# A change to a kernel

A Trainium2 kernel in raw Bass. Each change is traced through the code before it is run; then its result is given, and at the end why.

## The inputs

From the reference program:

~~~python
D_MODEL = 1024
BATCH = 1
SEQ = 512
DEPTH = 2
N_A = DEPTH // 2
N_B = DEPTH - N_A
RET_HEADS = 4
RET_QK_DIM = D_MODEL // RET_HEADS
RET_V_DIM = 2 * RET_QK_DIM
RET_V_TOTAL = RET_HEADS * RET_V_DIM
RET_CHUNK = 128
A_IN_WIDTH = 2 * D_MODEL + 2 * RET_V_TOTAL
SWA_HEAD_DIM = 64
SWA_Q_HEADS = D_MODEL // SWA_HEAD_DIM
SWA_KV_HEADS = SWA_Q_HEADS // 8
SWA_GROUP = SWA_Q_HEADS // SWA_KV_HEADS
SWA_Q_WIDTH = SWA_Q_HEADS * SWA_HEAD_DIM
KV_WIDTH = SWA_KV_HEADS * SWA_HEAD_DIM
WINDOW = 128
BLOCK = 128
REL_BUCKETS = 32
REL_MAX_DIST = 128
EPS = 1e-6
DEPTH_2 = 1
D_MIX = D_MODEL
MLA_HEADS = 4
MLA_NOPE = 128
MLA_ROPE = 64
MLA_QK = MLA_NOPE + MLA_ROPE
MLA_V = 128
MLA_Q_LORA = 384
MLA_KV_LORA = 256
DIFF_HEADS = 4
DIFF_DQK = 64
DIFF_DV = 2 * DIFF_DQK
IN_MLA = MLA_Q_LORA + MLA_KV_LORA + MLA_ROPE
IN_DIFF_Q = DIFF_HEADS * 2 * DIFF_DQK
IN_DIFF_V = DIFF_HEADS * DIFF_DV
IN_COLS = IN_MLA + 2 * IN_DIFF_Q + IN_DIFF_V
ROPE_THETA = 10000.0
Q_BLOCK = 128
RMS_EPS = 1e-6
def setup_inputs(seed=0):
    out = dict(first_inputs(seed))
    for name, value in second_inputs(seed + 1).items():
        if name != "x":
            out[name + "_2"] = value
    return out
def setup_inputs(seed=0):
    import zlib
    import numpy as np
    out = dict(_drawn_inputs(seed))
    spreads = {}
    factors = {'kv_norm_g': 8.0,
     'k_norm_g': 8.0,
     'b_norm_g': 8.0,
     'b_q_norm_g': 8.0,
     'b_sinks': 6.701,
     'ada_b_2': 4.533,
     'norm1_g_2': 8.0,
     'mla_q_lat_g_2': 22.472,
     'mla_w_q_up_2': 5.953,
     'mla_kv_lat_g_2': 24.598,
     'mla_w_kv_up_2': 3.583,
     'mla_q_g_2': 25.12,
     'mla_k_g_2': 8.0,
     'diff_q_g_2': 64.0,
     'diff_k_g_2': 64.0,
     'diff_lq1_2': 64.0,
     'diff_lk1_2': 64.0,
     'diff_lq2_2': 200.0,
     'diff_lk2_2': 8.0,
     'diff_subln_g_2': 200.0,
     'norm2_g_2': 8.0,
     'peer_w_q_2': 3.006,
     'peer_sub_keys_2': 3.026,
     'peer_u_2': 3.343,
     'peer_v_2': 3.0}
    for name, (base, spread) in spreads.items():
        noise = np.random.default_rng([zlib.crc32(name.encode()), seed]).standard_normal(out[name].shape)
        drawn = base * np.exp(spread * noise) if base else spread * noise
        out[name] = __import__('jax').numpy.asarray(drawn.astype(out[name].dtype))
    for name, factor in factors.items():
        out[name] = (out[name] * factor).astype(out[name].dtype)
    return out
~~~

## The kernel

This version passes the check below. Parts that the changes do not touch are left out, as marked.

~~~python
from collections import namedtuple
from contextlib import ExitStack
import numpy as np
import concourse.bass as bass
from concourse import mybir
F32 = mybir.dt.float32
U32 = mybir.dt.uint32
F32R = mybir.dt.float32r
BF16 = mybir.dt.bfloat16
ALU = mybir.AluOpType
ACT = mybir.ActivationFunctionType
AX = mybir.AxisListType
P = 128
T = 512
NT = T // P
D = 1024
KD = D // P
# ... lines 18 to 21 left out
SWA_H, SWA_D, SWA_KV = 16, 64, 2
SWA_W = 2 * P
MLA_H, NOPE, ROPE = 4, 128, 64
Q_LAT, KV_LAT = 384, 256
DIFF_H = 4
HALF = ROPE // 2
# ... lines 28 to 50 left out
NPIECE = 4
# ... lines 52 to 60 left out
for _name, _n in (("sinks", SWA_H), ("mq_g", ROPE), ("mk_g", ROPE), ("dq_g", ROPE), ("dk_g", ROPE),
                  ("lq1", ROPE), ("lk1", ROPE), ("lq2", ROPE), ("lk2", ROPE)):
# ... lines 63 to 76 left out
def plan_jobs():
# ... lines 78 to 128 left out
    for n in range(6):
        for t in range(NT):
            jobs.add("c_in", n, t)
# ... lines 132 to 179 left out
def plan_headnorms():
# ... lines 181 to 184 left out
    for n, (heads, width) in enumerate(((1, Q_LAT), (1, KV_LAT), (1, ROPE), (8, ROPE), (8, ROPE))):
        units += [(("c_in", n, t), heads, width) for t in range(NT)]
    proj = len(units)
    for t in range(NT):
        units += [(("q_nope", t), MLA_H, NOPE), (("q_rope", t), MLA_H, ROPE)]
    units += [(("k_nope", t), MLA_H, NOPE) for t in range(NT)]
    return units, swa, proj
def network(nc, ins, out, upto=99):
    jobs, att_units = plan_jobs()
    hn_units, HN_SWA, HN_PROJ = plan_headnorms()
    HN_ALL = len(hn_units)
    Piece = namedtuple("Piece", "name src kt kind last")
    pieces = []
    def cut(name, src, width, kt, kind, last=None, count=None):
        n = src.shape[1] // (width * kt)
        return [Piece(name + (p,), src[:, p * kt * width:(p + 1) * kt * width], kt, kind,
                      last if kind == "plain" or p == n - 1 else None) for p in range(n)]
    def mixed(a, b):
        return [x for pair in zip(a, b) for x in pair]
    a_in = [cut(("a_in", n), ins["a_w_in"][n], BANK, 2, "split", ("a_in", n, 3)) for n in range(12)]
    ada_w = [cut(("ada", n), ins["ada_w"][n], BANK, 2, "ada") for n in range(12)]
    b_in = [cut(("b_in", n), ins["b_w_in"][n], BANK, 2, "split", ("b_in", n, NT - 1)) for n in range(4)]
    pieces += a_in[0]
    for n in range(1, 12):
        pieces += mixed(a_in[n], ada_w[n - 1]) if n <= ADA_IN_A else a_in[n]
    for n in range(4):
        pieces += cut(("a_out", n), ins["a_w_out"][n], BANK, 2, "split", ("a_out", n // 2, NT - 1) if n % 2 else None)
    pieces += cut(("kv", 0), ins["w_kv"], 256, 4, "plain", ("kv", NT - 1))
    pieces += b_in[0]
    for n in range(1, 4):
        pieces += mixed(b_in[n], ada_w[ADA_IN_A + n - 1])
    pieces += ada_w[ADA_IN_A + 3]
    for n in range(2):
# ... lines 218 to 224 stand in the diff
    pieces += cut(("kv_up", 0), ins["w_kv_up"], 1024, 1, "plain", ("v_up", NT - 1))
    for n in range(2):
        pieces += cut(("c_out", n), ins["c_w_out"][n], BANK, 2, "split", ("c_out", n, NT - 1))
    for f in range(2 * PEER_H):
        pieces += cut(("pq", f), ins["peer_w_q"][f], P, KD, "plain", ("pqT", f))
# ... lines 230 to 235 stand in the diff
        def sb(name, shape, dt=F32):
            address[name] = (nc.sbuf_base + 31) // 32 * 32
            return ctx.enter_context(nc.sbuf_tensor(name, shape, dt))
        def sem(name):
            return ctx.enter_context(nc.semaphore(name))
        xres = sb("xres", [P, NT, D])
        ring = sb("ring", [P, 3 * NPIECE * PIECE])
        hT = sb("hT", [P, KD, T])
        work = sb("work", [P, 24576])
        tables = sb("tables", [P, 4096])
        tmp = sb("tmp", [P, 2, BANK])
        ysum = sb("ysum", [P, BANK])
        hot_j2 = sb("hot_j2", [P, BANK])
        cols = sb("cols", [P, NCOLS])
        iota = sb("iota", [P, NKEYS])
        consts = sb("consts", [P, NROWS + 2 * NT * HALF + P + 8 * 16])
        rows = consts[:, 0:NROWS]
        ident = sb("ident", [P, P])
        trig = consts[:, NROWS:NROWS + 2 * NT * HALF].rearrange("p (a t d) -> p a t d", a=2, d=HALF)
        ones = consts[:, NROWS + 2 * NT * HALF:NROWS + 2 * NT * HALF + P]
        minus_half = sb("minus_half", [P, 16])
        stat = sb("stat", [P, 4, NT])
        rstat = sb("rstat", [P, 3, 16])
        hstat = sb("hstat", [P, 4, 3, 8])
        modcol = sb("modcol", [P, 6, KD])
        csil = sb("csil", [P, KD])
        lam = sb("lam", [P, 8])
        astat = consts[:, NROWS + 2 * NT * HALF + P:].rearrange("p (a n) -> p a n", n=16)
        ps = ctx.enter_context(nc.psum_tensor("ps", [P, NB, BANK], F32))
        def parts(name, of, at, *dims):
# ... lines 266 to 268 left out
        def W(at, *dims):
            n = int(np.prod(dims))
            v = work[:, at:at + n]
            if len(dims) == 2:
                v = v.rearrange("p (a b) -> p a b", b=dims[1])
            elif len(dims) == 3:
                v = v.rearrange("p (a b c) -> p a b c", b=dims[1], c=dims[2])
            elif len(dims) == 4:
                v = v.rearrange("p (a b c d) -> p a b c d", b=dims[1], c=dims[2], d=dims[3])
            return v
# ... lines 279 to 284 left out
        w_hi = [parts(f"w_hi{q}", "ring", (NPIECE + 2 * q) * PIECE, PIECE) for q in range(NPIECE)]
        w_lo = [parts(f"w_lo{q}", "ring", (NPIECE + 2 * q + 1) * PIECE, PIECE) for q in range(NPIECE)]
        x_hi = parts("x_hi", "hT", 0, KD, T)
        x_lo = {"a": parts("x_lo_a", "xres", 0, KD, T), "b": parts("x_lo_b", "work", 4096, KD, T),
                "c": parts("x_lo_c", "work", 19968, KD, T)}
        o_hi = {"a_out": parts("o_hi_a", "work", 0, RET_K, T), "b_out": parts("o_hi_b", "work", 4096, KD, T),
                "c_out": parts("o_hi_c", "work", 4096, KD, T)}
        o_lo = {"a_out": parts("o_lo_a", "work", 8192, RET_K, T), "b_out": parts("o_lo_b", "work", 8192, KD, T),
                "c_out": parts("o_lo_c", "work", 10240, KD, T)}
        trigA = tables[:, 0:1024].rearrange("p (a t) -> p a t", a=2)
        decay = tables[:, 1024:3072].rearrange("p (h t) -> p h t", h=RET_H)
        causal = tables[:, 3072:3968]
        gates = tables[:, 0:2048].rearrange("p (a d) -> p a d", a=2)
        a_q, a_k = W(0, RET_H, 2, T), W(4096, RET_H, 2, T)
        a_v, a_z = W(8192, NT, 2048), W(16384, NT, 2048)
        a_sT = hT[:, :, :].rearrange("p (b j) t -> p b j t", b=2)
        a_xn = W(8192, NT, D)
        bias_in = W(7296, 784)
        bias_w, bias_hot, bias_mask = bias_in[0:32, 0:16], bias_in[0:32, 16:400], bias_in[0:SWA_H, 400:784]
        b_kvT, b_qT, b_xn, b_qn = W(0, KD, T), W(4096, KD, T), W(16384, NT, D), W(8192, NT, D)
        b_bias = W(12288, SWA_H, SWA_W)
        b_z = W(16384, NT, D)
        b_kv, b_kn, b_kT = W(20480, NT, 256), W(21504, NT, SWA_KV, 2, SWA_D), W(22528, SWA_KV, 2, T)
        b_s = [W(0, SWA_H, SWA_W), W(8192, SWA_H, SWA_W)]
        b_pT = hT[:, :, :].rearrange("p (a b) t -> p (a b t)", b=1)
        c_xn = W(0, NT, D)
        c_ql, c_kvl, c_kpe = W(4096, NT, Q_LAT), W(5632, NT, KV_LAT), W(6656, NT, ROPE)
        c_dq, c_dk, c_dv = W(8192, NT, 512), W(10240, NT, 512), W(12288, NT, 512)
        c_dqr, c_dkr, c_kper = W(0, NT, 512), W(2048, NT, 512), W(7168, NT, 2, ROPE)
        c_qlT, c_kvlT = W(14336, 3, T), W(15872, 2, T)
        c_kpeT, c_qdT, c_kdT = W(16896, 2, T), W(17920, DIFF_H, T), W(19968, DIFF_H, 2, T)
# ... lines 316 to 321 stand in the diff
        d_xn, d_qT, d_s = W(0, NT, D), W(4096, 2, T), W(5120, 4, NT, NKEYS)
        EK = NE * TOPK
        early = [Ranking(
            scr=W(7168, 2 * NE, NKEYS), cand=W(8192, NE, 256), cscr=W(9216, NE, 256), eq=None,
            v=W(11264, 2, NE, TOPK), idxf=W(11392 + b * 2 * EK, 2, NE, TOPK), idx=W(11584, 2, NE, TOPK).bitcast(U32),
            pos=W(11680, 3, EK).bitcast(U32), posf=W(11840 + b * 2 * EK, 2, EK)) for b in range(2)]
        pick_eq = [[ring[:, at:at + EK * TOPK].rearrange("p (k a) -> p k a", a=TOPK)
                    for at in (4096 + (2 * b + a) * EK * TOPK for a in range(2))] for b in range(2)]
        r_sel, r_g, r_sum = W(12288, 2, NE, PEER_H, TOPK), W(13312, NE, PEER_H, TOPK), W(13824, 2, NE * PEER_H)
        late_s = W(14336, 2 * PEER_H, NKEYS)
        keys = W(16384, 2 * PEER_H, NKEYS)
        kept = [hT[:, k, 0:GATHERED * P] for k in range(KD)]
        iT, jT = kept[0][:, 0:P].bitcast(BF16), kept[0][:, P:2 * P].bitcast(BF16)
        gT = [kept[1][:, 0:P].bitcast(BF16), kept[1][:, P:2 * P].bitcast(BF16), kept[2][:, 0:P].bitcast(BF16)]
        r_astage, r_cstage = kept[2][:, P:P + 8], kept[2][:, P + 8:P + 16]
        eidx = kept[3].bitcast(U32)
        late_sel = [kept[3][:, P:2 * P], ident[:]]
        g_kept = kept[4]
        r_a, r_coef = kept[5][:, 0:SLOTS], kept[5][:, SLOTS:2 * SLOTS]
        r_y = tables[:, 0:D]
        late_keep = ring[:, 10240:12288].rearrange("p (f n) -> p f n", n=NKEYS)
        LateRanking = namedtuple("LateRanking", "stage rank g out sum hold")
        def late_places(place):
            def Y(at, *dims):
                n = int(np.prod(dims))
                return place[:, at:at + n].rearrange("p (a b) -> p a b", b=dims[-1]) if len(dims) == 2 else \
                    place[:, at:at + n].rearrange("p (a b c) -> p a b c", b=dims[1], c=dims[2])
            return LateRanking(
                stage=Y(0, 2, NKEYS),
                rank=Ranking(
# ... lines 352 to 357 left out
        spread = [W(0, QKEYS, DT), W(QKEYS * DT, QKEYS, DT)]
        u_ring, v_ring = W(16384, 2, PAIR, KD, P), W(20480, 2, PAIR, D)
# ... lines 360 to 370 left out
        piece_loaded = [sem(f"piece_loaded{s}") for s in range(NPIECE)]
# ... lines 372 to 480 left out
        def raw(*name):
            c = place[name]
            n = pieces[c].src.shape[1]
            at = c % NPIECE * PIECE
            return ring[:, at:at + n].rearrange("p (k c) -> p k c", k=pieces[c].kt)
        def arrived(eng, *name):
            c = place[name]
            eng.wait_ge(piece_loaded[c % NPIECE], 16 * (c // NPIECE + 1))
        def high_low(*name):
            q = split_at[name]
            n = splits[q].src.shape[1]
            return [v[q % NPIECE][:, 0:n].rearrange("p (k c) -> p k c", k=splits[q].kt) for v in (w_hi, w_lo)]
        def used(eng, piece):
            if piece.last is None:
# ... lines 495 to 501 left out
        def _(sp):
            for t in range(NT):
                sp.dma_start(xres[:, t, :], ins["x"][t * P:(t + 1) * P, :]).then_inc(x_loaded[t], 16)
                if t == 0:
                    sp.dma_start(ident[:], ins["ident"]).then_inc(const_loaded, 16)
                    sp.dma_start(cols[:], ins["cols"]).then_inc(const_loaded, 16)
            for c, piece in enumerate(pieces):
                name = piece.name
                if name == ("a_in", 1, 0):
                    sp.dma_start(trigA, ins["trig_a"]).then_inc(ret_loaded, 16)
                    sp.dma_start(decay, ins["decay"]).then_inc(ret_loaded, 16)
                if c >= NPIECE:
                    before = pieces[c - NPIECE]
                    if before.kind == "ada":
                        sp.wait_ge(ada_step, KD * before.name[1] + 2 * before.name[2] + 2)
                    elif before.kind == "split":
                        sp.wait_ge(w_split, split_at[before.name] + 1)
                    else:
                        full(sp, *before.last)
                at = c % NPIECE * PIECE
                sp.dma_start(ring[:, at:at + piece.src.shape[1]], piece.src).then_inc(piece_loaded[c % NPIECE], 16)
                if name == ("pq", 0, 0):
                    full(sp, "c_out", 1, NT - 1)
                    sp.dma_start(keys[:], ins["sub_keys"].rearrange("p (a n) -> p a n", n=NKEYS)).then_inc(keys_loaded, 16)
                if name == ("a_out", 0, 3):
                    drained(sp, "ret_s", RET_H - 1, NT - 1)
                    sp.dma_start(gates, ins["gate_b"]).then_inc(gate_bias, 16)
                    full(sp, "a_in", 11, 3)
                    for t in range(NT):
                        sp.dma_start(xres[:, t, :], ins["x"][t * P:(t + 1) * P, :]).then_inc(x_again, 16)
            full(sp, "peer_s", 2 * PEER_H - 1)
            u_rows = ins["u_steps"].rearrange("n p c -> p n c")
            v_rows = ins["peer_v"].rearrange("(i n) d -> i n d", i=NKEYS)
# ... lines 535 to 556 left out
        def _(pe):
            opened = [0]
            def start(*key):
                assert jobs.number[key] == opened[0], key
                opened[0] += 1
                b, use = jobs(*key)
                if use:
                    pe.wait_ge(bank_free[b], use)
                return ps[:, b, :]
            def end(mm, *key):
                mm.then_inc(bank_full[jobs(*key)[0]], 1)
            def transposes(key, src, ready=None):
                o = start(*key)
                for t in range(NT):
                    s = src(t)
                    if ready is not None:
                        ready(t)
                    mm = pe.transpose(o[0:s.shape[1], t * P:(t + 1) * P], s, ident[:])
                end(mm, *key)
            def stream_transposes(name, xn, n):
                def one(k, t):
                    mm = pe.transpose(ps[:, jobs(name, k)[0], t * P:(t + 1) * P], xn[:, t, k * P:(k + 1) * P], ident[:])
                    if t == NT - 1:
                        end(mm, name, k)
# ... lines 581 to 589 left out
            def project(keys_, names, x, tokens, width, tile_major=0, ready=None, first=True, last=True):
                os = [start(*key) if first else ps[:, jobs(*key)[0], :] for key in keys_]
                steps, k = [], 0
                for name in names:
                    steps.append((name, range(k, k + splits[split_at[name]].kt)))
                    k += len(steps[-1][1])
                major = len(steps) - tile_major
                def one(i, name, ks):
                    whi, wlo = high_low(*name)
                    for k in ks:
                        if ready is not None and i == 0:
                            pe.wait_ge(x_low, ready + k + 1)
                        kw = k - ks[0]
                        for n, (a, b) in enumerate(((0, 0), (0, 1), (1, 0))):
# ... lines 604 to 612 left out
                for name, ks in steps[:major]:
                    pe.wait_ge(w_split, split_at[name] + 1)
                    for i in range(4):
                        mm = one(i, name, ks)
                        if last and name == names[-1]:
                            end(mm, *keys_[i])
                    if name in counted:
                        mm.then_inc(w_used, 1)
                for name, ks in steps[major:]:
                    pe.wait_ge(w_split, split_at[name] + 1)
                for i in range(4) if tile_major else ():
                    for name, ks in steps[major:]:
                        mm = one(i, name, ks)
                        if name == names[-1]:
                            end(mm, *keys_[i])
                        elif i == 3:
                            mm.then_inc(w_used, 1)
            def tokens_by_features(key, lhsT, w, kt, c0, width, t, ready=None):
                o = start(*key)
                for k in range(kt):
                    if ready is not None and t == 0:
# ... lines 634 to 636 left out
                end(mm, *key)
# ... lines 638 to 644 left out
            def ada(n):
# ... lines 646 to 654 left out
                end(mm, "ada", n)
# ... lines 656 to 659 left out
            end(pe.matmul(o[0:SWA_H, 0:384], bias_w, bias_hot, start=True, stop=True), "bias", 0)
            pe.wait_ge(made, 1)
            for n in range(12):
                project([("a_in", n, i) for i in range(4)], [("a_in", n, p) for p in range(4)],
                        (x_hi, x_lo["a"], 0), n >= RET_H, BANK, ready=0 if n == 0 else None)
                if n < ADA_IN_A:
                    ada(n)
            for h in range(RET_H + 1):
                if h < RET_H:
                    pe.wait_ge(qk_done, 4 * (h + 1))
                    for j in range(NT):
                        o = start("ret_s", h, j)
                        for e in range(2):
                            mm = pe.matmul(o[:, 0:T - j * P], a_k[:, h, e, j * P:(j + 1) * P],
                                           a_q[:, h, e, j * P:T], start=(e == 0), stop=(e == 1))
                        end(mm, "ret_s", h, j)
                if h >= 1:
# ... lines 677 to 679 left out
                    for i in range(NT):
# ... lines 681 to 685 left out
                        end(mm, "ret_o", g, i)
# ... lines 687 to 693 left out
            for p in range(2):
                arrived(pe, "kv", 0, p)
            for t in range(NT):
                tokens_by_features(("kv", t), b_kvT, lambda k: raw("kv", 0, k // 4)[:, k % 4, :], KD, 0, 256, t, "xT_b")
            for n in range(4):
                project([("b_in", n, t) for t in range(NT)], [("b_in", n, p) for p in range(4)],
                        (x_hi, x_lo["b"], 0), True, BANK, ready=KD if n == 0 else None)
# ... lines 701 to 709 left out
            for n in range(NT + 1):
                if n < NT:
                    k0 = max(n - 1, 0) * P
                    w0 = P if n == 0 else 0
                    for i in range(8):
# ... lines 715 to 721 left out
                                           b_qT[:, 2 * (i // 2) + m, n * P:(n + 1) * P],
                                           b_kT[:, i // 4, i % 2, k0:(n + 1) * P], start=True, stop=True)
                        end(mm, "swa_s", n, i)
                if n >= 1:
                    q = n - 1
                    for i in range(8):
                        pe.wait_ge(sw_e, SWA_H * q + 2 * i + 2)
                        o = start("swa_pT", q, i)
                        for m in range(2):
                            for kt in range(1 if q == 0 else 0, 2):
                                c = (2 * m + kt) * P
                                mm = pe.transpose(o[:, c:c + P], b_s[q % 2][:, 2 * i + m, kt * P:(kt + 1) * P],
                                                  ident[:])
                        end(mm, "swa_pT", q, i)
                    for g in range(SWA_KV):
                        o = start("swa_o", q, g)
                        for hh in range(8):
                            h = 8 * g + hh
                            drained(pe, "swa_pT", q, h // 2)
                            for kt in range(1 if q == 0 else 0, 2):
                                mm = pe.matmul(o[:, hh * SWA_D:(hh + 1) * SWA_D],
                                               b_pT[:, h * SWA_W + kt * P:h * SWA_W + (kt + 1) * P],
                                               b_kv[:, q - 1 + kt, P + g * SWA_D:P + (g + 1) * SWA_D],
                                               start=(kt == (1 if q == 0 else 0)), stop=(kt == 1))
                        end(mm, "swa_o", q, g)
            for k in range(KD):
                transposes(("zT_b", k), lambda t: b_z[:, t, k * P:(k + 1) * P],
                           lambda t: pe.wait_ge(sw_zg, SWA_KV * (t + 1)))
            output("b_out", [("zT_b", k) for k in range(KD)], 1)
            if upto <= 2:
# ... lines 752 to 757 stand in the diff
                transposes(("qlT", i), lambda t: c_ql[:, t, i * P:(i + 1) * P],
                           lambda t: drained(pe, "c_in", 0, t))
            for i in range(2):
                transposes(("kvlT", i), lambda t: c_kvl[:, t, i * P:(i + 1) * P],
                           lambda t: drained(pe, "c_in", 1, t))
            for i in range(3):
                drained(pe, "qlT", i)
            for p in range(3):
                arrived(pe, "q_up", 0, p)
            w = lambda k: raw("q_up", 0, k)[:, 0, :]
            for t in range(NT):
                tokens_by_features(("q_nope", t), c_qlT, w, 3, 0, 512, t)
                tokens_by_features(("q_rope", t), c_qlT, w, 3, 512, 256, t)
            for i in range(2):
                drained(pe, "kvlT", i)
            for p in range(2):
                arrived(pe, "kv_up", 0, p)
            w = lambda k: raw("kv_up", 0, k)[:, 0, :]
            for t in range(NT):
                tokens_by_features(("k_nope", t), c_kvlT, w, 2, 0, 512, t)
                tokens_by_features(("v_up", t), c_kvlT, w, 2, 512, 512, t)
            pe.wait_ge(rope_done, 3)
            for h in range(DIFF_H):
                transposes(("qdT", h), lambda t: c_dqr[:, t, h * P:(h + 1) * P])
                transposes(("kdT", h), lambda t: c_dkr[:, t, h * P:(h + 1) * P])
            transposes(("kpeT", 0), lambda t: c_kper[:, t, :, :].rearrange("p a d -> p (a d)"))
            for h in range(MLA_H):
                transposes(("qnT", h), lambda t: c_qn[:, t, h * P:(h + 1) * P],
                           lambda t: drained(pe, "q_nope", t))
                transposes(("knT", h), lambda t: c_kn[:, t, h * P:(h + 1) * P],
# ... lines 788 to 800 left out
            for n in range(n_units + 3):
                if n < n_units:
# ... lines 803 to 805 left out
                    if kind == "m":
                        pe.matmul(o[:, 0:N], c_qnT[:, h, q], c_knT[:, h, 0:N], start=True, stop=False)
                        mm = pe.matmul(o[:, 0:N], c_qrT[:, h // 2, q], c_kpeT[:, h % 2, 0:N], start=False, stop=True)
                        end(mm, "att_s", n, 0)
                    else:
                        mm = pe.matmul(o[:, 0:N], c_qdT[:, h, q], c_kdT[:, h, 0, 0:N], start=True, stop=True)
                        end(mm, "att_s", n, 0)
                        o = start("att_s", n, 1)
                        mm = pe.matmul(o[:, 0:N], c_qdT[:, h, q], c_kdT[:, h, 1, 0:N], start=True, stop=True)
                        end(mm, "att_s", n, 1)
                if n >= 3:
# ... lines 817 to 820 left out
                    if m in (0, MLA_H * NT):
                        for t in range(NT):
                            drained(pe, *(("v_up", t) if kind == "m" else ("c_in", 5, t)))
# ... lines 824 to 827 left out
                    end(mm, "att_o", m)
                if 2 <= n < n_units + 2:
# ... lines 830 to 840 left out
                    end(mm, "att_pT", m)
# ... lines 842 to 850 left out
            for f in range(2 * PEER_H + 1):
                if f < 2 * PEER_H:
                    arrived(pe, "pq", f, 0)
                    w = raw("pq", f, 0)
                    o = start("pqT", f)
                    for k in range(KD):
                        if f == 0:
                            drained(pe, "xT_d", k)
                        mm = pe.matmul(o, w[:, k, :], hT[:, k, :],
                                       start=(k == 0), stop=(k == KD - 1))
                    end(mm, "pqT", f)
                if f >= 1:
# ... lines 863 to 870 left out
                    end(mm, "peer_s", g)
                if f == 2 * PEER_H - 2:
                    for i in range(GATHERED * 2):
                        t, half = i // 2, i % 2
                        o = start("h2", i)
                        for k in range(4):
                            mm = pe.transpose(o[:, k * P:(k + 1) * P], hT[:, half * 4 + k, t * P:(t + 1) * P], ident[:])
                        end(mm, "h2", i)
# ... lines 879 to 886 left out
            def dense_u(s, load):
                pe.wait_ge(u_loaded[s], load)
                for j in range(PAIR):
                    for k in range(KD):
                        mm = pe.matmul(ps[:, 4 + s, j * DT:(j + 1) * DT], u_ring[:, s, j, k, :],
                                       hT[:, k, GATHERED * P:T], start=(k == 0), stop=(k == KD - 1))
# ... lines 893 to 907 left out
            for i in range(3):
# ... lines 909 to 913 left out
                end(mm, "pairs", i)
# ... lines 915 to 939 left out
        def _(dve):
# ... lines 941 to 944 left out
            def add_residual(name, n, xn, gate=None):
                for half in range(2):
                    for t in range(NT):
# ... lines 948 to 953 left out
                        if gate is None:
# ... lines 955 to 962 left out
            def ada(n):
                if n >= 1:
                    full(dve, "ada", n - 1)
                for k in range(KD):
                    if k % 2 == 0:
                        arrived(dve, "ada", n, k // 2)
                    w = raw("ada", n, k // 2)[:, k % 2, :]
# ... lines 970 to 987 left out
            for k in range(KD):
                o = full(dve, "xT_a", k)
                dve.wait_ge(x_high, k + 1)
                taken(dve.scalar_tensor_tensor(x_lo["a"][:, k, :], o, col("a_g", k), x_hi[:, k, :], ALU.mult,
# ... lines 992 to 1002 left out
            for n in range(12):
                if n < ADA_IN_A:
                    ada(n)
                if n < RET_H:
                    for i, dst in enumerate((a_q, a_k)):
# ... lines 1008 to 1027 left out
            for h in range(RET_H + 1):
                if h < RET_H:
                    for j in range(NT):
# ... lines 1031 to 1033 left out
                        taken(dve.tensor_tensor(a_sT[:, h % 2, j, 0:T - j * P], o[:, 0:T - j * P],
                                                decay[:, h, 0:T - j * P], ALU.mult), "ret_s", h, j)
# ... lines 1036 to 1055 left out
            for k in range(KD):
# ... lines 1057 to 1060 left out
                taken(dve.scalar_tensor_tensor(x_lo["b"][:, k, :], o, col("b_g", k), x_hi[:, k, :], ALU.mult,
# ... lines 1062 to 1096 left out
            def hn_run(n0, n1, dst, after=None):
                for n in range(n0, n1 + 2):
                    if n < n1:
                        hn_reduce(n)
                    if n >= n0 + 2:
                        hn_scale(n - 2, dst(n - 2))
                        if after is not None:
# ... lines 1104 to 1125 left out
            for i, (part, g) in enumerate(((1, "n1_g"), (4, "n2_g"))):
# ... lines 1127 to 1204 left out
            for k in range(KD):
# ... lines 1206 to 1209 left out
                taken(dve.scalar_tensor_tensor(tmp[:, k % 2, :], o, modcol[:, 1, k:k + 1], x_hi[:, k, :], ALU.mult,
                                               ALU.subtract), "xT_c", k)
                drained(dve, "xT_c", k)
                dve.tensor_scalar(x_lo["c"][:, k, :], tmp[:, k % 2, :], modcol[:, 0, k:k + 1], None,
                                  ALU.add).then_inc(x_low, 1)
            for i in range(2):
                dve.tensor_tensor_reduce(out=ysum[:, i * ROPE:(i + 1) * ROPE], in0=row(f"lq{i + 1}"),
# ... lines 1217 to 1223 left out
            def c_dst(n):
                key = hn_units[n][0]
                if key[0] == "c_in":
                    return [c_ql, c_kvl, c_kpe, c_dq, c_dk][key[1]][:, key[2], :]
                return {"q_nope": c_qn, "q_rope": c_qr, "k_nope": c_kn}[key[0]][:, key[1], :]
            rope_n = [0, 0]
            def rope(src, dst, heads, gain, t):
                x = src[:, t, :].rearrange("p (h d) -> p h d", d=ROPE)
                y = dst(t).rearrange("p (h d) -> p h d", d=ROPE)
                g = gain.unsqueeze(1).to_broadcast([P, heads, ROPE])
# ... lines 1234 to 1243 left out
                a, b = x[:, :, 0:HALF], x[:, :, HALF:ROPE]
                dve.tensor_tensor(y[:, :, 0:HALF], a, cos, ALU.mult).then_inc(rope_t, 1)
                dve.tensor_tensor(t0, b, sin, ALU.mult).then_inc(rope_t, 1)
                dve.tensor_tensor(y[:, :, HALF:ROPE], b, cos, ALU.mult).then_inc(rope_t, 1)
# ... lines 1248 to 1250 left out
                dve.tensor_tensor(y[:, :, HALF:ROPE], y[:, :, HALF:ROPE], t1, ALU.add).then_inc(rope_t, 1)
# ... lines 1252 to 1255 left out
            def c_rope(n):
                key, heads, width = hn_units[n]
                if key[1] >= 2:
                    drained(dve, *key)
                    src, dst, gain = ((c_kpe, lambda t: c_kper[:, t, 0, :], "mk_g"),
# ... lines 1261 to 1271 left out
            full(dve, "c_in", 5, NT - 1)
# ... lines 1273 to 1302 left out
            def att_scores(n):
# ... lines 1304 to 1306 left out
                for c in range(1 if kind == "m" else 2):
# ... lines 1308 to 1314 left out
                    taken(dve.tensor_tensor_reduce(
                        out=c_s[:, sl, 0:N], in0=o[:, 0:N], in1=mask,
                        scale=float((NOPE + ROPE) ** -0.5 if kind == "m" else ROPE ** -0.5), scalar=LOWEST,
# ... lines 1318 to 1391 left out
            for k in range(0, KD, 2):
                o = full(dve, "xT_d", k)
                taken(dve.tensor_scalar(hT[:, k, :], o, modcol[:, 4, k:k + 1], modcol[:, 3, k:k + 1],
                                        ALU.mult, ALU.add), "xT_d", k)
            class Steps:
# ... lines 1397 to 1401 left out
                def settle(self):
                    dve.wait_ge(self.semaphore, self.before + self.done)
                    if self.hold is not None:
# ... lines 1405 to 1486 left out
            for i, dst in enumerate((iT, jT)):
# ... lines 1488 to 1490 left out
            split = Steps(gate_part)
            split(dve.tensor_copy(gT[0], o[:, 0:DT]))
            split.settle()
            split(dve.tensor_tensor(g_rest[0], o[:, 0:DT], gT[0], ALU.subtract))
            split.settle()
            split(dve.tensor_copy(gT[1], g_rest[0]))
            split.settle()
            split(dve.tensor_tensor(g_rest[1], g_rest[0], gT[1], ALU.subtract))
            split.settle()
# ... lines 1500 to 1504 left out
            def one_hots(q, m, t0, s):
# ... lines 1506 to 1511 left out
                for part in range(PARTS):
                    last = dve.tensor_tensor(hot_j[s][part], hot_j[s][2], of(gT[part], QKEYS), ALU.mult)
# ... lines 1514 to 1630 left out
        def _(act):
            act.dma_start(rows[:], ins["rows"]).then_inc(row_loaded, 16)
            act.dma_start(iota[:], ins["iota"]).then_inc(row_loaded, 16)
            act.dma_start(causal, ins["causal"]).then_inc(row_loaded, 16)
            act.dma_start(trig[:], ins["trig"]).then_inc(row_loaded, 16)
            act.dma_start(bias_w, ins["rel_bias"]).then_inc(row_loaded, 16)
            act.dma_start(bias_hot, ins["bias_hot"]).then_inc(row_loaded, 16)
            act.dma_start(bias_mask, ins["bias_mask"]).then_inc(row_loaded, 16)
            split_n = [0]
            def high_parts(upto):
                while split_n[0] < min(upto, len(splits)):
                    q = split_n[0]
                    piece = splits[q]
                    if q >= NPIECE:
                        used(act, splits[q - NPIECE])
                    arrived(act, *piece.name)
                    n = piece.src.shape[1]
                    at = place[piece.name] % NPIECE * PIECE
                    act.activation(w_hi[q % NPIECE][:, 0:n], ring[:, at:at + n], ACT.Copy).then_inc(w_high, 1)
                    split_n[0] += 1
            def high_parts_for(*name):
                high_parts(split_at[name] + NPIECE)
# ... lines 1653 to 1659 left out
            high_parts(NPIECE)
            for k in range(KD):
                o = full(act, "xT_a", k)
                act.activation(x_hi[:, k, :], o, ACT.Copy, scale=col("a_g", k)).then_inc(x_high, 1)
            act.activation(csil[:], col("c", 0, KD), ACT.Silu).then_inc(silu_c, 1)
            drained(act, "bias", 0)
            act.dma_start(ins["bias_rows"].rearrange("p h u -> h p u"),
# ... lines 1667 to 1675 left out
            high_parts(split_at["a_out", 0, 0] + NPIECE)
# ... lines 1677 to 1688 left out
            high_parts(split_at["b_in", 0, 0])
# ... lines 1690 to 1697 left out
            for k in range(KD):
# ... lines 1699 to 1701 left out
                act.activation(x_hi[:, k, :], o, ACT.Copy, scale=col("b_g", k)).then_inc(x_high, 1)
            high_parts(split_at["b_in", 0, 0] + NPIECE)
# ... lines 1704 to 1706 left out
            act.dma_start(b_bias, bass.AP(ins["bias_rows"].tensor, P - 1, [[SWA_H * 384 - 1, P], [384, SWA_H], [1, SWA_W]]))\
# ... lines 1708 to 1718 left out
            for n in range(4):
                high_parts_for("b_in", n, 3)
                for t in range(NT):
                    if n < 2:
                        hn_square(n * NT + t)
                        continue
                    o = full(act, "b_in", n, t)
                    taken(act.activation(b_z[:, t, (n - 2) * BANK:(n - 1) * BANK], o, ACT.Silu), "b_in", n, t)
            high_parts(split_at["b_out", 0, 0] + NPIECE)
# ... lines 1728 to 1731 left out
                    for i in range(1, 8, 2):
                        o = full(act, "swa_pT", q, i)
                        c0 = P if q == 0 else 0
                        dst = b_pT[:, 2 * i * SWA_W:(2 * i + 2) * SWA_W].rearrange("p (m c) -> p m c", m=2)
                        src = o.rearrange("p (m c) -> p m c", m=2)
                        if q >= 1:
                            full(act, "swa_o", q - 1, SWA_KV - 1)
                        taken(act.activation(dst[:, :, c0:SWA_W], src[:, :, c0:SWA_W], ACT.Copy), "swa_pT", q, i)
                if n < NT:
                    w0 = P if n == 0 else 0
                    act.wait_ge(sw_nm, 2 * (n + 1))
                    if n >= 1:
                        act.wait_ge(sw_rl, n)
                    for h in range(SWA_H):
                        s = b_s[n % 2][:, h, w0:SWA_W]
                        act.activation(s, s, ACT.Exp, bias=nm_[:, h:h + 1], accum_out=l_[:, h:h + 1]).then_inc(sw_e, 1)
                    act.activation(es_, d_, ACT.Exp).then_inc(sw_es, 1)
            for k in range(KD):
                o = full(act, "zT_b", k)
                act.activation(o_hi["b_out"][:, k, :], o, ACT.Copy).then_inc(o_high, 1)
            high_parts(split_at["c_in", 0, 0])
            if upto <= 2:
                return
            stream_squares(2, c_xn, from_out("b_out"))
            high_parts(split_at["c_in", 0, 0] + NPIECE)
            act.wait_ge(mod_done, 2)
            for k in range(KD):
                o = full(act, "xT_c", k)
                act.activation(x_hi[:, k, :], o, ACT.Identity, scale=modcol[:, 1, k:k + 1],
                               bias=modcol[:, 0, k:k + 1]).then_inc(x_high, 1)
# ... lines 1762 to 1768 stand in the diff
            for t in range(NT):
                o = full(act, "c_in", 5, t)
                taken(act.activation(c_dv[:, t, :], o, ACT.Copy), "c_in", 5, t)
            for n in range(HN_PROJ, HN_PROJ + 8):
                hn_square(n)
            for t in range(NT):
                hn_square(HN_PROJ + 8 + t)
                o = full(act, "v_up", t)
                taken(act.activation(c_v[:, t, :], o, ACT.Copy), "v_up", t)
            high_parts(split_at["c_out", 0, 0] + NPIECE)
            act.wait_ge(padded, 3)
            for h in range(DIFF_H):
                o = full(act, "kdT", h)
                act.activation(c_kdT[0:64, h, 0, :], o[0:64, :], ACT.Copy)
                taken(act.activation(c_kdT[64:128, h, 1, :], o[64:128, :], ACT.Copy), "kdT", h)
            for h in range(MLA_H):
                o = full(act, "knT", h)
                taken(act.activation(c_knT[:, h, :], o, ACT.Copy, scale=col("mk_g")), "knT", h)
            n_units = len(att_units)
            for n in range(n_units + 3):
                if n < n_units:
                    kind, h, i = att_units[n]
                    N = (i + 1) * P
                    for c in range(1 if kind == "m" else 2):
                        sl = (n if kind == "m" else 2 * n + c) % 8
                        act.wait_ge(at_nm, (n if n < 16 else 16 + 2 * (n - 16)) + c + 1)
                        s = c_s[:, sl, 0:N]
                        at = slice(n % 16, n % 16 + 1)
                        act.activation(s, s, ACT.Exp, bias=astat[:, 2 + c, at],
                                       accum_out=astat[:, 4 + c, at]).then_inc(at_p, 1)
# ... lines 1799 to 1822 left out
            high_parts(len(splits))
            stream_squares(3, d_xn, from_out("c_out"))
            for k in range(1, KD, 2):
                o = full(act, "xT_d", k)
                taken(act.activation(hT[:, k, :], o, ACT.Identity, scale=modcol[:, 4, k:k + 1],
# ... lines 1828 to 1883 left out
        def _(pool):
# ... lines 1885 to 1903 left out
                s = hstat[:, n % 4, :, 0:heads]
                rsqrt(s[:, 0, :], s[:, 1, :], s[:, 2, :], heads, width, hn_ms, n + 1, hn_r)
            split_n = [0]
            def low_parts(upto):
                while split_n[0] < min(upto, len(splits)):
                    q = split_n[0]
                    piece = splits[q]
                    n = piece.src.shape[1]
                    at = place[piece.name] % NPIECE * PIECE
                    pool.wait_ge(w_high, q + 1)
                    pool.tensor_tensor(w_lo[q % NPIECE][:, 0:n], ring[:, at:at + n], w_hi[q % NPIECE][:, 0:n],
                                       ALU.subtract).then_inc(w_split, 1)
                    split_n[0] += 1
            stream_rsqrt(0)
            low_parts(split_at["a_out", 0, 0] + NPIECE)
            for u in range(RET_H * NT):
                pool.wait_ge(z_sq, u + 1)
                rsqrt(rstat[:, 0, u:u + 1], rstat[:, 1, u:u + 1], rstat[:, 2, u:u + 1], 1, BANK, z_ms, u + 1, z_r)
            if upto <= 1:
                return
            low_parts(split_at["b_in", 0, 0])
            stream_rsqrt(1)
            low_parts(split_at["b_in", 0, 0] + NPIECE)
            pool.wait_ge(k_ss, 1)
            rsqrt(astat[:, 0, 0:8], astat[:, 1, 0:8], astat[:, 2, 0:8], 8, SWA_D, k_ms, 1, k_r)
            for n in range(2):
                low_parts(split_at["b_in", n, 3] + NPIECE)
                for t in range(NT):
                    hn_rsqrt(n * NT + t)
            low_parts(split_at["c_in", 0, 0])
            if upto <= 2:
# ... lines 1935 to 1941 stand in the diff
            for n in range(HN_PROJ, HN_ALL):
                hn_rsqrt(n)
            low_parts(split_at["c_out", 0, 0] + NPIECE)
            for u in range(DIFF_H * NT):
                pool.wait_ge(od_sq, u + 1)
                if u == 0:
                    drained(pool, "ret_o", RET_H - 1, NT - 1)
                pool.tensor_scalar(rstat[:, 1, u:u + 1], rstat[:, 0, u:u + 1], SUM_MAX, SQ_SCALE ** -2 / P,
                                   ALU.min, ALU.mult).then_inc(od_ms, 1)
                pool.wait_ge(od_ms, 2 * u + 1)
                pool.tensor_scalar(rstat[:, 1, u:u + 1], rstat[:, 1, u:u + 1], EPS, None, ALU.add).then_inc(od_ms, 1)
                pool.wait_ge(od_ms, 2 * u + 2)
                pool.tensor_tensor(rstat[:, 2, u:u + 1], rstat[:, 1, u:u + 1], minus_half[:, 0:1], ALU.pow).then_inc(od_r, 1)
            if upto <= 3:
                return
            low_parts(len(splits))
            stream_rsqrt(3)
            pool.wait_ge(row_loaded, 16 * 7)
            full(pool, "c_out", 1, NT - 1)
            steps_done = 0
            for h in range(PEER_H):
                halves = range(2) if h + 1 < PEER_H else range(1)
                eq = [v.rearrange("p (t k) a -> p t k a", k=TOPK) for v in pick_eq[h % 2]]
                pool.wait_ge(placed, h + 1)
                for a in halves:
                    numbers = early[h % 2].idxf[:, a].unsqueeze(2).to_broadcast([P, NE, TOPK, TOPK])
                    pool.tensor_tensor(eq[a], eq[a], numbers, ALU.mult).then_inc(pick_step, 1)
                width = TOPK // 2
                while width:
                    steps_done += len(halves)
                    pool.wait_ge(pick_step, steps_done)
# ... lines 1973 to 1986 left out
            for t in range(GATHERED):
                pool.wait_ge(gathering, t + 1)
                for phase, table in enumerate((ins["peer_u"], ins["peer_v"])):
# ... lines 1990 to 2006 left out
def _colvec(v):
    return np.ascontiguousarray(v.reshape(-1, P).T)
def shape_constants():
# ... lines 2010 to 2014 left out
    arg = (np.arange(T, dtype=f)[None, :] * angle[:, None]).astype(f)
    c["trig_a"] = np.stack([np.cos(arg), np.sin(arg)], 1).astype(f)
    log_gamma = np.log((1.0 - 2.0 ** (-5.0 - np.arange(RET_H))).astype(f)).astype(f)
    diff = np.arange(T)[None, :] - np.arange(P)[:, None]
# ... lines 2019 to 2023 left out
    ang = (np.arange(T, dtype=f)[:, None] * inv[None, :]).astype(f).reshape(NT, P, HALF).transpose(1, 0, 2)
# ... lines 2025 to 2033 left out
def lay_out(i):
    a = shape_constants()
    a["x"] = np.ascontiguousarray(i["x"].reshape(T, D))
# ... lines 2037 to 2052 left out
    a["c_kpe"] = _chunks(wc[:, Q_LAT + KV_LAT:Q_LAT + KV_LAT + ROPE], ROPE)[0]
    a["c_in2"] = _chunks(wc[:, Q_LAT + KV_LAT + ROPE:], BANK)
    wq = i["mla_w_q_up_2"][0].reshape(Q_LAT, MLA_H, NOPE + ROPE)
# ... lines 2056 to 2082 left out
def build(nc, arrays, upto=99):
    ins = {n: nc.dram_tensor(f"in_{n}", v.shape, F32, kind="ExternalInput").ap() for n, v in arrays.items()}
    ins["bias_rows"] = nc.dram_tensor("bias_rows", [P, SWA_H, 384], F32, kind="Internal").ap()
    out = nc.dram_tensor("out", [T, D], F32, kind="ExternalOutput").ap()
    v = dict(ins)
    v["trig_a"], v["decay"], v["trig"] = ins["trig_a"], ins["decay"], ins["trig"]
    network(nc, v, out, upto)
def kernel(**inputs):
# ... lines 2091 to 2097 left out
    return r.results[0]["out"].reshape(1, T, D)
~~~

## The check

Each version is built for the chip and then run in the instruction-level simulator with its race detector on. The run must end, and the outputs must be finite and agree with the reference within bounds. A version can fail by a data race, a semaphore race, a deadlock, NaN or inf, wrong values, a read of memory that it has not written, or a refusal by the build. The simulator fills memory that was never written with NaN and refuses most reads of bytes that still belong to an earlier tile.

## Change 1, to the kernel above

~~~diff
--- before.py
+++ after.py
@@ -218,7 +218,7 @@
         pieces += cut(("b_out", n), ins["b_w_out"][n], BANK, 2, "split", ("b_out", n, NT - 1))
     pieces += cut(("c_in", 0), ins["c_in0"], Q_LAT, 2, "split", ("c_in", 0, NT - 1))
     pieces += cut(("c_in", 1), ins["c_in1"], KV_LAT, 2, "split", ("c_in", 1, NT - 1))
-    pieces += cut(("c_in", 2), ins["c_kpe"], ROPE, KD, "split", ("c_in", 2, NT - 1))
+    pieces += cut(("c_in", 2), ins["c_kpe"], ROPE, KD, "plain", ("c_in", 2, NT - 1))
     for n in range(3):
         pieces += cut(("c_in", 3 + n), ins["c_in2"][n], BANK, 2, "split", ("c_in", 3 + n, NT - 1))
     pieces += cut(("q_up", 0), ins["w_q_up"], 768, 1, "plain", ("q_rope", NT - 1))
@@ -230,6 +230,9 @@
     place = {piece.name: c for c, piece in enumerate(pieces)}
     splits = [piece for piece in pieces if piece.kind == "split"]
     split_at = {piece.name: q for q, piece in enumerate(splits)}
+    c_ahead = {n: max(q for q, x in enumerate(splits) if x.name[0:2] == ("c_in", n)) + NPIECE for n in (0, 1, 3, 4)}
+    c_ahead[1] = split_at["c_in", 3, 0] + NPIECE - 1
+    c_ahead[0] = min(c_ahead[0], c_ahead[1])
     counted = {piece.name: n + 1 for n, piece in enumerate([x for x in splits if x.last is None])}
     with ExitStack() as ctx:
         address = {}
@@ -316,6 +319,7 @@
         c_qn, c_qr, c_kn, c_v = W(4096, NT, 512), W(6144, NT, 256), W(8192, NT, 512), W(10240, NT, 512)
         c_qnT, c_qrT, c_knT = W(1024, MLA_H, T), W(3072, 2, T), W(14336, MLA_H, T)
         c_qrr = [W(7680, 256), W(7936, 256), W(24064, 256), W(24320, 256)]
+        c_low = W(19968, KD, T)
         c_s = W(4096, 8, BANK)
         c_pT = hT[:, :, :]
         c_om, c_od = W(8192, NT, 512), W(0, NT, 512)
@@ -752,6 +756,17 @@
                 return
             stream_transposes("xT_c", c_xn, 2)
             for n, width in enumerate((Q_LAT, KV_LAT, ROPE, BANK, BANK, BANK)):
+                if n == 2:
+                    arrived(pe, "c_in", 2, 0)
+                    w = raw("c_in", 2, 0)
+                    for t in range(NT):
+                        o = start("c_in", 2, t)
+                        for k in range(KD):
+                            for x in (hT, c_low):
+                                mm = pe.matmul(o[:, 0:ROPE], x[:, k, t * P:(t + 1) * P], w[:, k, :],
+                                               start=(k == 0 and x is hT), stop=(k == KD - 1 and x is c_low))
+                        end(mm, "c_in", 2, t)
+                    continue
                 project([("c_in", n, t) for t in range(NT)], [x.name for x in splits if x.name[0:2] == ("c_in", n)],
                         (x_hi, x_lo["c"], 0), True, width, ready=2 * KD if n == 0 else None)
             for i in range(3):
@@ -1762,7 +1777,8 @@
             act.wait_ge(lam_dve, 2)
             act.activation(lam[:, 2:4], lam[:, 0:2], ACT.Exp).then_inc(lam_act, 1)
             for n in range(5):
-                high_parts(max(q for q, x in enumerate(splits) if x.name[0:2] == ("c_in", n)) + NPIECE)
+                if n != 2:
+                    high_parts(c_ahead[n])
                 for t in range(NT):
                     hn_square(HN_SWA + n * NT + t)
             high_parts(split_at["c_out", 0, 0])
@@ -1935,7 +1951,8 @@
                 return
             stream_rsqrt(2)
             for n in range(5):
-                low_parts(max(q for q, x in enumerate(splits) if x.name[0:2] == ("c_in", n)) + NPIECE)
+                if n != 2:
+                    low_parts(c_ahead[n])
                 for t in range(NT):
                     hn_rsqrt(HN_SWA + n * NT + t)
             low_parts(split_at["c_out", 0, 0])
~~~

### Trace

1. The hunks, in order.
- `c_kpe` piece ("c_in", 2, 0): kind changes from "split" to "plain". `KD` x `ROPE` = 512 columns, one ring slot.
- `c_ahead`: new Python table of split limits.
- `c_low = W(19968, KD, T)`: new view of `work`, words 19968 to 24063.
- PE loop: n == 2 gets its own matmuls on `hT`, `c_low` and the raw ring slot, into the banks of ("c_in", 2, t).
- ACT and Pool: `high_parts`/`low_parts` skip n == 2 and take `c_ahead[n]`.

2. Numbering. Let s be the split index of ("c_in",0,0) and p its place.
- Widths 384, 256 and 512 at kt 2 give four pieces each.
- Splits: c0 is s..s+3, c1 s+4..s+7, c3 s+8..s+11, c4 s+12..s+15, c5 s+16..s+19, `c_out` from s+20.
- Places are unchanged, since c2 stays one piece: c2 is p+8, c3 p+9..p+12, c4 p+13..p+16, c5 p+17..p+20.
- `c_ahead[0]` = min(s+7, s+11) = s+7. `c_ahead[1]` = s+8+3 = s+11. `c_ahead[3]` = s+15 and `c_ahead[4]` = s+19. All are exclusive limits.
- The old c2 piece had `last` set and so was absent from `counted`; the `w_used` numbering does not move.

3. Does the raw slot hold the right data when PE reads it? `arrived(pe, "c_in", 2, 0)` waits on `piece_loaded`. `raw` takes n = 512 and reshapes with kt = 8 to [P, 8, 64], and `w[:, k, :]` is [128, 64]. The old project used the same k-major layout through `high_low`. The load of p+8 follows `w_split` reaching s+5 for p+4, that is, after both ACT and Pool have read that slot. The overwrite by p+12 now takes the `else` branch, `full(sp, *before.last)` = full ("c_in",2,3). That increment sits on the last matmul of t = 3. The Trainium skill's tensor page states that matmuls complete in program order, so all 32 output-and-k steps have read the slot. Closed on both ends.

4. Who writes `c_low` before PE reads it? `x_lo["c"]` is `parts("x_lo_c", "work", 19968, KD, T)`, the same base. The body of `parts` is left out, but the packing settles the width. `o_hi_b` at 4096 and `o_lo_b` at 8192 are KD*T = 4096 elements apart, and `w_hi`/`w_lo` slots are one PIECE of words apart, so elements take four bytes. `F32R` fits this. `x_hi` lies over `hT` at 0 in the same way. DVE writes each k with `.then_inc(x_low, 1)`, and PE waits for `x_low` up to 2*KD + 8 during n = 0. That DVE step reads `x_hi`, so ACT's high part precedes it. All 8 k of both views are therefore written before n = 2.

5. Is the value right? The high part is `x_hi`, and the low part is (o*scale − x_hi) + shift. Their sum is x. PE adds hi·w and lo·w in float32 over k = 0..7: `start` only at k = 0 with `hT`, `stop` only at k = 7 with `c_low`. `x is hT` compares the tuple's own object, so it is true for the first item. Old terms were hi·whi, hi·wlo and lo·whi; the new sum also includes lo·wlo. Operands are [128,128] stationary and [128,64] moving, both float32, with a 64-column output inside one bank. The kernel already feeds `hT` slices and raw weights to `pe.matmul` in the `pqT` loop. Legal and accurate.

6. Is the new accumulation safe in PSUM? Each t runs one complete group in its own job's bank, opened by `start(...)`, which waits on `bank_free` when the bank was used before and asserts the job order. `jobs.add("c_in", n, t)` gives n-major, t-minor order, which the loop follows. No second group opens between.

7. Could ACT wait for a piece that cannot arrive? At n = 0, q = s+4..s+6 wait on uses of s..s+2, which are counted steps of project c0. At n = 1, q = s+7 waits for full ("c_in",0,3); s+8..s+10 wait on uses of s+4..s+6 in project c1, and need places p+9..p+11. Those loads wait for `w_split` s+6, s+7 and s+8. Pool reaches s+8 after its c0 `hn_rsqrt`, once ACT has done q = s+7. No cycle there.

8. What of s+11, whose place p+12 now waits on c2 being full? If it were in the n = 1 batch, ACT would hold back the c1 squares. PE's c2 banks may depend on c0 drains, which lag two units into c1 in `hn_run`. The limit s+11 is exclusive, so s+11 is left to n = 3, after ACT has issued every c2 square. By then SP has p+12 released. The dangerous loop is cut by the limit itself.

9. n = 3: q = s+11 uses splits[s+7], full ("c_in",1,3), already met. s+12..s+14 wait on uses of s+8..s+10, needing project c3 to start. If its banks wait for c1's t = 2, 3 scales, those need reductions of c2 t = 0, 1, whose squares ACT issued before this batch. Pool likewise runs `hn_rsqrt` for c2 before `low_parts(s+15)`. n = 4: s+15 waits for full c3, s+16..s+18 on uses of c4. Then `high_parts(s+20)` covers s+19, loaded after p+16 is split. The chain closes at every stage, with the bank table itself left out.

10. Later effects. Splits from c3 on move by one `w_hi`/`w_lo` slot. `q - NPIECE` and `used` follow the new list, so reuse stays ordered. The eight `c_out` splits cover all four slots before the ranking stage reuses `ring`; Pool waits there for full ("c_out",1,NT-1). `c_kdT` overlays words 19968 onward, but ACT's data follow `kdT` transposes issued after all of c_in, and project c5 also reads `x_lo["c"]` later than the new reads. The new read extends no lifetime.

11. Weighing. The riskiest new access is the ring slot of c2, now read directly by PE; `full(sp, *before.last)` closes its overwrite, and `c_ahead[1]` keeps that new wait from forming a cycle. No fault was found in the printed lines. The remaining risk lies in the unprinted bank table and the body of `parts`. The forecast is that the version passes.

Verdict before the run: it passes the check (chance of passing: 88 in 100).

### Result

The version read memory that it had not written, or went out of bounds.

~~~text
RuntimeError: Attempt to read data for sbuf tensor hT (id: 8) accessed memory that's potentially conflicting with
  - x_hi_57 (line 270, 
~~~

## Trying a fix

The message refuses a read through `hT` because its bytes conflict with `x_hi_57`; it is cut before any further overlapping names. `x_hi = parts("x_hi", "hT", 0, KD, T)` lies over `hT`, and ACT writes the xT_c high parts through `x_hi`. The new loop `for x in (hT, c_low):` reads those bytes through the underlying tensor, so the order is sound but the tensor is the wrong one. `c_low = W(19968, KD, T)` repeats the slip: DVE writes these words through `x_lo["c"]`, while the view belongs to `work`. A repair must read both halves through the tensors that wrote them, as float32 to match the raw weights; `parts` likely gives F32R, hence a bitcast. More waits would not change the tensor read. Patching the loop mends both reads and leaves `c_low` unneeded.

~~~diff
--- before.py
+++ after.py
@@ -320,5 +320,4 @@
         c_qnT, c_qrT, c_knT = W(1024, MLA_H, T), W(3072, 2, T), W(14336, MLA_H, T)
         c_qrr = [W(7680, 256), W(7936, 256), W(24064, 256), W(24320, 256)]
-        c_low = W(19968, KD, T)
         c_s = W(4096, 8, BANK)
         c_pT = hT[:, :, :]
@@ -763,7 +762,7 @@
                         o = start("c_in", 2, t)
                         for k in range(KD):
-                            for x in (hT, c_low):
-                                mm = pe.matmul(o[:, 0:ROPE], x[:, k, t * P:(t + 1) * P], w[:, k, :],
-                                               start=(k == 0 and x is hT), stop=(k == KD - 1 and x is c_low))
+                            for i, x in enumerate((x_hi, x_lo["c"])):
+                                mm = pe.matmul(o[:, 0:ROPE], x[:, k, t * P:(t + 1) * P].bitcast(F32), w[:, k, :],
+                                               start=(k == 0 and i == 0), stop=(k == KD - 1 and i == 1))
                         end(mm, "c_in", 2, t)
                     continue
~~~

Both operands now name the tensors through which ACT and DVE wrote them, and the earlier `x_low` waits already order the writes. The bitcast keeps the four-byte width and the float32 product with `w`. No semaphore, bank or address changes. The remaining risks are how the left-out `parts` types its tensors, and a cycle of waits around place p+12 that the early stop hid. Both look smaller than the mended fault, so a pass is expected. Chance of passing: 84 in 100.

The patched version passed the check.

The run confirms that the message goes once both operands are read through `x_hi` and `x_lo["c"]`; the patched version was not run on a chip. The patch only quiets the check: addresses, waits and products stay as they were. It gives up no overlap and no part of the change. The `x_lo["c"]` half was not tested alone, and the F32R type that `parts` is said likely to give is a guess at left-out lines.

## Why change 1 failed

The rule, from the message and the stated check: bytes last written under one tensor are refused to most reads under another that lies over them. `parts` makes such a tensor of its own, while `W(...)` only slices `work`. Before the change `project` was handed `(x_hi, x_lo["c"], 0)` for n == 2 as well, so the reader and the last writer shared a tensor.

On a chip the names do not exist. The bytes and the waits on `x_low` are identical before and after, so only the checker objects; the repair satisfies its ownership rule rather than moving data.

The trace in hindsight. Step 4 went wrong. It asked "Who writes `c_low` before PE reads it?" and answered with addresses: "the same base" and "`x_hi` lies over `hT` at 0 in the same way". It established bytes and order, then assumed that equal address meant a permitted read. The printed call `parts("x_hi", "hT", 0, KD, T)` carries a tensor name of its own and places it by the name and offset of another. Together with `address[name]` recorded in `sb`, that points to a second tensor over `hT`, though the body of `parts` is left out.

Step 5 cited `pqT` as precedent for float32 `hT` operands. There the `xT_d` results are written to `hT[:, k, :]` and read by the same name, so it does not cover bytes last written as `x_hi`, and the step's "Legal" did not hold under this check. Step 11 ranked the ring slot as the riskiest access; the `hT` read was. Steps 7 to 9, on the waits, agree with the patched version, which keeps the `c_ahead` limits and ran to its end.

To carry over. When a change reads an overlaid buffer through a new name, compare the tensor name of the last writer with that of the reader, besides address and order: this simulator refuses most reads of bytes last written under another tensor.
